# A change to a kernel

A Trainium2 kernel in raw Bass. Each change is traced through the code before it is run; then its result is given, and at the end why.

## The inputs

From the reference program:

~~~python
D_MODEL = 1024
BATCH = 1
SEQ = 512
DEPTH = 2
DEC_BATCH = 8
DEC_SEQ = 16
PAST_LEN = 1024
CHUNK = 64
N_EVEN = (DEPTH + 1) // 2
N_ODD = DEPTH // 2
H_A = 4
DK_A = 64
DV_A = 128
R_A = 16
GATE_NORM_A = 16.0
A_QK = H_A * DK_A
A_V = H_A * DV_A
H_B = 8
D_B = 64
B_W = H_B * D_B
BAND_CHUNKS = 8
WIN_B = BAND_CHUNKS * CHUNK
MAX_REL = 128
H_C = 16
D_C = 64
C_W = H_C * D_C
Q_BLOCK = 128
FOX_BIAS_INIT = 2.0
D_FF = 2816
EPS = 1e-6
E_IN = 2 * A_QK + 2 * A_V + R_A + 3 * B_W
O_IN = 3 * C_W + H_C
kernel_name = "hybrid_streaming_gla_band_fox_macaron"
_drawn_inputs = setup_inputs
def setup_inputs(seed: int = 0) -> dict:
    key = jax.random.key(seed)
    ks = iter(jax.random.split(key, 32))
    def nrm(shape, scale):
        return jax.random.normal(next(ks), shape, jnp.float32) * scale
    lb = min(WIN_B, PAST_LEN)
    return {
        "x_prompt": nrm((BATCH, SEQ, D_MODEL), 1.0),
        "x_sample": nrm((DEC_BATCH, DEC_SEQ, D_MODEL), 1.0),
        "state_gla": nrm((N_EVEN, DEC_BATCH, H_A, DK_A, DV_A), 0.5),
        "cache_band_k": nrm((N_EVEN, DEC_BATCH, lb, H_B, D_B), 1.0),
        "cache_band_v": nrm((N_EVEN, DEC_BATCH, lb, H_B, D_B), 1.0),
        "cache_fox_k": nrm((N_ODD, DEC_BATCH, PAST_LEN, H_C, D_C), 1.0),
        "cache_fox_v": nrm((N_ODD, DEC_BATCH, PAST_LEN, H_C, D_C), 1.0),
        "cache_fox_logf": jax.nn.log_sigmoid(FOX_BIAS_INIT + nrm((N_ODD, DEC_BATCH, PAST_LEN, H_C), 1.0)),
        "norm_g": 1.0 + nrm((DEPTH, 3, D_MODEL), 0.05),
        "ffn_w_gu": nrm((DEPTH, 2, D_MODEL, 2 * D_FF), D_MODEL ** -0.5),
        "ffn_w_down": nrm((DEPTH, 2, D_FF, D_MODEL), D_FF ** -0.5),
        "even_w_in": nrm((N_EVEN, D_MODEL, E_IN), D_MODEL ** -0.5),
        "gla_w_alpha_up": nrm((N_EVEN, R_A, A_QK), R_A ** -0.5),
        "gla_b_alpha": nrm((N_EVEN, A_QK), 0.1),
        "gla_norm_g": 1.0 + nrm((N_EVEN, DV_A), 0.05),
        "band_rel_bias": nrm((N_EVEN, H_B, 2 * MAX_REL + 1), 0.5),
        "even_w_out": nrm((N_EVEN, A_V + B_W, D_MODEL), (A_V + B_W) ** -0.5),
        "odd_w_in": nrm((N_ODD, D_MODEL, O_IN), D_MODEL ** -0.5),
        "fox_b_f": FOX_BIAS_INIT + nrm((N_ODD, H_C), 0.1),
        "odd_w_out": nrm((N_ODD, C_W, D_MODEL), C_W ** -0.5),
        "final_norm_g": 1.0 + nrm((D_MODEL,), 0.05),
    }
def setup_inputs(seed=0):
    import zlib
    import numpy as np
    out = dict(_drawn_inputs(seed))
    spreads = {}
    factors = {}
    for name, (base, spread) in spreads.items():
        noise = np.random.default_rng([zlib.crc32(name.encode()), seed]).standard_normal(out[name].shape)
        drawn = base * np.exp(spread * noise) if base else spread * noise
        out[name] = __import__('jax').numpy.asarray(drawn.astype(out[name].dtype))
    for name, factor in factors.items():
        out[name] = (out[name] * factor).astype(out[name].dtype)
    return out
~~~

## The kernel

This version passes the check below. Parts that the changes do not touch are left out, as marked.

~~~python
import numpy as np
import concourse.bass as bass
from concourse import mybir
from contextlib import ExitStack
F32 = mybir.dt.float32
F32R = mybir.dt.float32r
BF16 = mybir.dt.bfloat16
I32 = mybir.dt.int32
ALU = mybir.AluOpType
ACT = mybir.ActivationFunctionType
P = 128
D_MODEL, SEQ, DEC_BATCH, DEC_SEQ, PAST = 1024, 512, 8, 16, 1024
T = SEQ + DEC_BATCH * DEC_SEQ
TT = T // P
KT = D_MODEL // P
HALF = T // 2
D_FF = 2816
# ... lines 18 to 25 left out
SLAB = 16 * P
# ... lines 27 to 29 left out
FF_TILES = D_FF // P
GROUPS = ((0, 6), (6, 14), (14, 22))
FFN_SLABS = FF_TILES + KT * len(GROUPS)
# ... lines 33 to 40 stand in the diff
MIX_SLABS = 1 + IN_SLABS + TOK_SLABS + OUT_SLABS
IN_UNITS = 1 + 2 * IN_SLABS + 4 * TOK_SLABS
OUT_UNITS = KT
OWN_UNITS = {"even": {2: 2, 4: 2, 8: 2}, "odd": {4: 4, 6: 2}}
SQ_STEPS = KT + 1
def plan():
    out, slab, unit, norm, side = [], 0, 0, 0, 0
    for kind, index in (("ffn", 0), ("even", 0), ("ffn", 1), ("ffn", 2), ("odd", 0), ("ffn", 3)):
        out.append(dict(kind=kind, index=index, slab=slab, unit=unit, norm=norm, side=side,
# ... lines 50 to 55 left out
def trunk_program(nc, ins, outs):
    PLAN, _, UNITS, NORMS = plan()
# ... lines 58 to 76 left out
    first_squares = place("first_squares", [P, KT, T], F32, at_ffh[0])
# ... lines 78 to 81 left out
    wb_hi = place("wb_hi", [P, 8, BLOCK], F32R, at_w + 2 * SLAB * 4)
# ... lines 83 to 86 left out
    sq_sum = place("sq_sum", [P, T], F32, at_acc)
# ... lines 88 to 95 left out
    mean_model = const("mean_model", [P, 1])
# ... lines 97 to 135 left out
    arena = w_raw[:, :, :].rearrange("p s (b c) -> p (s b) c", c=BLOCK)
# ... lines 137 to 191 left out
    ps = ctx.enter_context(nc.psum_tensor("ps", [P, 8, 512], F32))
# ... lines 193 to 202 left out
    def row_of(t, j, lo=0, hi=None):
# ... lines 204 to 207 left out
    def sem(name):
        if name not in made:
            made[name] = ctx.enter_context(nc.semaphore(name))
        return made[name]
    x_loaded = [sem(f"x_loaded{i}") for i in range(KT // 2)]
    gains_loaded, consts_loaded = sem("gains_loaded"), sem("consts_loaded")
    raw_loaded = [sem("raw_loaded0"), sem("raw_loaded1")]
    hi_done, lo_done = sem("hi_done"), sem("lo_done")
    unit_ready, unit_free = sem("unit_ready"), sem("unit_free")
    silu_done, h_hi_done, h_lo_done = sem("silu_done"), sem("h_hi_done"), sem("h_lo_done")
    sq_done, acc_done = sem("sq_done"), sem("acc_done")
    rs_step, diag_done = sem("rs_step"), sem("diag_done")
    stats_ready, y_done, xn_hi_done, xn_lo_done = sem("stats_ready"), sem("y_done"), sem("xn_hi_done"), sem("xn_lo_done")
    prod_done, logit_done = sem("prod_done"), sem("logit_done")
    y_stored, masks_cast = sem("y_stored"), sem("masks_cast")
    plain_hi, sum_hi, plain_lo, sum_lo, sum_done = (
        sem(n) for n in ("plain_hi", "sum_hi", "plain_lo", "sum_lo", "sum_done"))
    product_done, first_copied, pair_hi, pair_lo, evicted, gate_ready = (
        sem(n) for n in ("product_done", "first_copied", "pair_hi", "pair_lo", "evicted", "gate_ready"))
    inv_ready, x_updated = sem("inv_ready"), sem("x_updated")
    xs_sum_hi, xs_sum_lo, squares_added = sem("xs_sum_hi"), sem("xs_sum_lo"), sem("squares_added")
    xs_sum, xs_hi_done, xs_lo_done, raw_first = sem("xs_sum"), sem("xs_hi_done"), sem("xs_lo_done"), sem("raw_first")
    def slab_src(ph, kind, s):
        k = ph["index"]
        mix = 0 if ph["kind"] == "even" else 1
# ... lines 233 to 236 left out
    for ph in PLAN:
# ... lines 238 to 260 left out
        for g_, (lo, hi) in enumerate(GROUPS):
# ... lines 262 to 298 left out
        last = None
# ... lines 300 to 351 left out
        for tt in range(TT):
# ... lines 353 to 358 left out
        for tt in range(TT):
# ... lines 360 to 367 left out
        for tt in range(TT):
# ... lines 369 to 384 left out
    def split_dve(dve, r, m, k0, side):
        hi, lo = xn[side]
# ... lines 387 to 390 left out
        nc.vector.scalar_tensor_tensor(out=row_of(lo, m), in0=row_of(x_res, m), scalar=g_col,
                                       in1=row_of(hi, m).bitcast(F32), op0=ALU.mult,
                                       op1=ALU.subtract).then_inc(xn_lo_done, 1)
    def add_dve(dve, m, q, u, coef):
        dve.wait_ge(unit_ready, q + 1)
        nc.vector.scalar_tensor_tensor(out=tile_of(x_res, m), in0=unit_ap(u), scalar=coef, in1=tile_of(x_res, m),
                                       op0=ALU.mult, op1=ALU.add).then_inc(unit_free, 1)
    def acc_dve(dve, m, u, sq_base):
        r_sq, r_acc = sq_base
        dve.wait_ge(sq_done, r_sq + m + 1)
        dve.wait_ge(acc_done, r_acc + 1 + m)
        nc.vector.tensor_tensor(out=sq_sum[:, :], in0=sq_sum[:, :], in1=gate[:, u % 2, :],
                                op=ALU.add).then_inc(acc_done, 1)
    def sq_act(act, m, u, sq_base):
# ... lines 405 to 410 left out
        nc.scalar.activation(gate[:, u % 2, :], row_of(x_res, m), ACT.Square).then_inc(sq_done, 1)
    def clear_sum(dve):
        nc.vector.memset(sq_sum[:, :], 0.0).then_inc(acc_done, 1)
    def up_at(ph, t):
        g_ = [lo <= t < hi for lo, hi in GROUPS].index(True)
        return ph["index"] * FF_TILES + t, ph["slab"] + t + KT * g_, g_
    def down_at(ph, g_):
        return ph["slab"] + GROUPS[g_][1] + KT * g_, ph["unit"] + KT * g_
    def slot_of(ph, name):
        return (SLOTS.index(name) + 4 * (ph["slab"] % 2)) % 8
    def at_x_sum(ph):
# ... lines 422 to 433 stand in the diff
        return arena[:, raw_block(n, name), :]
    def blocks(a, b):
        return arena[:, a:b + 1:b - a, :]
    OF_PRODUCT = {"P1": "A11", "P2": "A12", "P3": "S4", "P4": "A22", "P5": "S1", "P6": "S2", "P7": "S3"}
    IN_PRODUCT = {w: p for p, w in OF_PRODUCT.items()}
    def xs_of(ph, name):
        blocks, first = xs[ph["side"]]
        if name == "P5":
# ... lines 442 to 444 left out
    def g_of(ph, m, table=None):
        c = ph["norm"] * KT + m
        return (gains if table is None else table)[:, c:c + 1]
    def low_act(act, ph, m):
        (hi, lo), (t_hi, t_lo) = xs[ph["side"]]
        nc.scalar.activation(hi[:, 0, m, :], x_res[:, m, 0:HALF], ACT.Copy, scale=g_of(ph, m)).then_inc(xs_hi_done, 1)
        act.wait_ge(xs_sum, sum_before(ph, m) + 1)
        nc.scalar.activation(t_hi[:, m, :], x_diff(m), ACT.Copy, scale=g_of(ph, m)).then_inc(xs_hi_done, 1)
    def high_act(act, ph, m, scaled, lo_count):
# ... lines 454 to 459 left out
        nc.scalar.activation(scaled, x_res[:, m, :], ACT.Copy, scale=g_of(ph, m)).then_inc(xs_hi_done, 1)
        nc.scalar.activation(hi[:, 1:3, m - 4, :], halves(x_res[:, m, :]), ACT.Copy, scale=g_of(ph, m)
                             ).then_inc(xs_hi_done, 1)
    def sums_act(act, ph, m):
        hi = xs[ph["side"]][0][0]
        act.wait_ge(xs_sum, sum_before(ph, m) + 3)
        nc.scalar.activation(hi[:, 3:6, m - 4, :], x_sums[:, :, :], ACT.Copy).then_inc(xs_sum_hi, 1)
# ... lines 467 to 473 left out
        (hi, lo), (t_hi, t_lo) = xs[ph["side"]]
# ... lines 475 to 490 left out
        hi, lo = xs[ph["side"]][0]
# ... lines 492 to 494 left out
    def sums_dve(dve, ph, m, scaled):
        a, s0 = m - 4, sum_before(ph, m)
        if a:
            dve.wait_ge(xs_sum_lo, 4 * ph["index"] + a)
        else:
            dve.wait_ge(xs_lo_done, lo_before(ph, 4))
        nc.vector.scalar_tensor_tensor(out=x_sums[:, 0, :], in0=x_res[:, a, HALF:T],
                                       scalar=g_of(ph, a, minus_gains), in1=scaled[:, HALF:T],
                                       op0=ALU.mult, op1=ALU.add).then_inc(xs_sum, 1)
        dve.wait_ge(xs_sum, s0 + 1)
        nc.vector.scalar_tensor_tensor(out=x_sums[:, 1, :], in0=x_res[:, a, 0:HALF],
                                       scalar=g_of(ph, a), in1=x_sums[:, 0, :],
                                       op0=ALU.mult, op1=ALU.add).then_inc(xs_sum, 1)
        dve.wait_ge(xs_sum, s0 + 2)
        nc.vector.tensor_tensor(out=x_sums[:, 2, :], in0=scaled[:, 0:HALF], in1=x_sums[:, 1, :],
                                op=ALU.subtract).then_inc(xs_sum, 1)
    def sums_lo_dve(dve, ph, m):
        hi, lo = xs[ph["side"]][0]
        dve.wait_ge(xs_sum_hi, 4 * ph["index"] + m - 3)
        nc.vector.tensor_tensor(out=lo[:, 3:6, m - 4, :], in0=x_sums[:, :, :], in1=hi[:, 3:6, m - 4, :].bitcast(F32),
                                op=ALU.subtract).then_inc(xs_sum_lo, 1)
    def xs_wait(pe, ph, name, k):
        if name in ("P1", "P5"):
            pe.wait_ge(xs_lo_done, lo_before(ph, k) + (1 if name == "P1" else 2))
        elif name in ("P2", "P3"):
            pe.wait_ge(xs_lo_done, lo_before(ph, 4 + k) + 1)
        else:
            pe.wait_ge(xs_sum_lo, 4 * ph["index"] + k + 1)
    def sum_first(dve, ph, t):
        u, n, _ = up_at(ph, t)
# ... lines 525 to 528 left out
        nc.vector.tensor_tensor(out=arena[:, at_x_sum(ph), :], in0=raw_part(n, "A21"), in1=raw_part(n, "A22"),
                                op=ALU.add).then_inc(sum_done, 1)
    def sum_two(dve, ph, t):
        u, n, _ = up_at(ph, t)
        dve.wait_ge(sum_done, 3 * u + 1)
        if u:
            dve.wait_ge(sum_lo, 2 * u - 1)
        nc.vector.tensor_tensor(out=sum_yy[:, :, :], in0=blocks(raw_block(n, "A11"), at_x_sum(ph)),
                                in1=blocks(raw_block(n, "A21"), raw_block(n, "A11")),
                                op=ALU.subtract).then_inc(sum_done, 1)
    def sum_last(dve, ph, t):
        u, n, _ = up_at(ph, t)
        dve.wait_ge(sum_done, 3 * u + 2)
        if u:
            dve.wait_ge(sum_lo, 2 * u)
        nc.vector.tensor_tensor(out=arena[:, at_z_sum(ph), :], in0=raw_part(n, "A12"), in1=sum_yy[:, 1, :],
                                op=ALU.subtract).then_inc(sum_done, 1)
    def pair_hi_step(act, ph, t, used=None, count=0):
        u, n, _ = up_at(ph, t)
        act.wait_ge(sum_done, 3 * u + 1)
        if used is not None:
            act.wait_ge(used, count)
        nc.scalar.activation(wb_hi[:, slots_of(ph, "P2"), :], blocks(raw_block(n, "A12"), at_x_sum(ph)),
                             ACT.Copy).then_inc(pair_hi, 1)
    def pair_lo_step(dve, ph, t):
        u, n, _ = up_at(ph, t)
        two = slots_of(ph, "P2")
        dve.wait_ge(pair_hi, u + 1)
        nc.vector.tensor_tensor(out=wb_lo[:, two, :], in0=blocks(raw_block(n, "A12"), at_x_sum(ph)),
                                in1=wb_hi[:, two, :].bitcast(F32), op=ALU.subtract).then_inc(pair_lo, 1)
    def two_hi_step(act, ph, t, used=None, count=0):
        u, n, _ = up_at(ph, t)
        act.wait_ge(sum_done, 3 * u + 2)
        if used is not None:
            act.wait_ge(used, count)
        nc.scalar.activation(wb_hi[:, slots_of(ph, "P7"), :], sum_yy[:, :, :], ACT.Copy).then_inc(sum_hi, 1)
    def two_lo_step(dve, ph, t):
        u, n, _ = up_at(ph, t)
        two = slots_of(ph, "P7")
        dve.wait_ge(sum_hi, 2 * u + 1)
        nc.vector.tensor_tensor(out=wb_lo[:, two, :], in0=sum_yy[:, :, :],
                                in1=wb_hi[:, two, :].bitcast(F32), op=ALU.subtract).then_inc(sum_lo, 1)
    def last_hi_step(act, ph, t, used=None, count=0):
        u, n, _ = up_at(ph, t)
        act.wait_ge(sum_done, 3 * u + 3)
        if used is not None:
            act.wait_ge(used, count)
        nc.scalar.activation(wb_hi[:, slot_of(ph, "P3"), :], arena[:, at_z_sum(ph), :], ACT.Copy).then_inc(sum_hi, 1)
    def last_lo_step(dve, ph, t):
        u, n, _ = up_at(ph, t)
        slot = slot_of(ph, "P3")
        dve.wait_ge(sum_hi, 2 * u + 2)
        nc.vector.tensor_tensor(out=wb_lo[:, slot, :], in0=arena[:, at_z_sum(ph), :], in1=wb_hi[:, slot, :].bitcast(F32),
                                op=ALU.subtract).then_inc(sum_lo, 1)
    def plain_hi_step(act, ph, t, name, used=None, count=0, given=False):
        u, n, _ = up_at(ph, t)
        slot = slot_of(ph, IN_PRODUCT[name])
        if not given:
            act.wait_ge(raw_loaded[n % 2], RAW_COUNT[n])
        if used is not None:
            act.wait_ge(used, count)
        nc.scalar.activation(wb_hi[:, slot, :], raw_part(n, name), ACT.Copy).then_inc(plain_hi, 1)
    def plain_lo_step(pool, ph, t, name, at_count=0):
        u, n, _ = up_at(ph, t)
        slot = slot_of(ph, IN_PRODUCT[name])
        pool.wait_ge(plain_hi, 2 * u + (1 if name == "A11" else 2))
        if name == "A22":
            pool.wait_ge(sum_done, 3 * u + 3)
            pool.wait_ge(pair_lo, u + 1)
        if at_count:
            pool.wait_ge(product_done, at_count)
        nc.gpsimd.tensor_tensor(out=wb_lo[:, slot, :], in0=raw_part(n, name), in1=wb_hi[:, slot, :].bitcast(F32),
                                op=ALU.subtract).then_inc(lo_done if name == "A22" else plain_lo, 1)
    def tile_blocks_dve(dve, ph, t, m):
# ... lines 603 to 605 left out
        elif m == 6:
            sum_last(dve, ph, t)
            pair_lo_step(dve, ph, t)
# ... lines 609 to 617 stand in the diff
    def bank_of(name):
        return PRODUCTS.index(name)
    def bank_read(pe, u, name):
        if name == "P1":
            pe.wait_ge(first_copied, u + 1)
        else:
# ... lines 624 to 639 stand in the diff
        pe.wait_ge(diag_done, DIAG0[ph["norm"]] + TT)
        if part:
            pe.wait_ge(inv_ready, 2 * ph["index"] + 1)
        diag = DIAG[ph["side"]][:, spread_cols(part)]
        nc.tensor.matmul(ps[:, STATS_BANK, 0:diag.shape[1]], ones[:, :], diag, start=True, stop=True
                         ).then_inc(stats_spread, 1)
    def ffn_norm_dve(dve, ph):
        r = ph["norm"]
        dve.wait_ge(stats_ready, r + 1)
        rs_chain(dve, ps[:, STATS_BANK, 0:TT], 0, TT, RS_NORM0[r])
# ... lines 650 to 652 left out
        for tt in range(TT):
            nc.scalar.activation(DIAG[ph["side"]][:, tt * P:(tt + 1) * P], ident[:, :], ACT.Copy,
                                 scale=rs[1][:, tt:tt + 1]).then_inc(diag_done, 1)
    def ffn_inv_act(act, ph, part):
        act.wait_ge(stats_spread, 2 * ph["index"] + part + 1)
        cols = spread_cols(part)
        nc.scalar.activation(inv_rms[:, cols], ps[:, STATS_BANK, 0:cols.stop - cols.start], ACT.Copy
                             ).then_inc(inv_ready, 1)
    stats_spread = sem("stats_spread")
    def ffn_pe(pe, ph):
        h_hi, h_lo = hid[ph["side"]]
        def product(t, name):
            u, n, g_ = up_at(ph, t)
            first = t == 0
            w = OF_PRODUCT[name]
            if w == "A11":
                pe.wait_ge(plain_lo, u + 1)
            elif w == "A22":
                pe.wait_ge(lo_done, n + 1)
            elif w in ("A12", "S1"):
                pe.wait_ge(pair_lo, u + 1)
            else:
                pe.wait_ge(sum_lo, 2 * u + (2 if w == "S4" else 1))
            bank = bank_of(name)
            if t > GROUPS[g_][0]:
                bank_read(pe, u - 1, name)
            elif ph["unit"] + KT * g_:
                pe.wait_ge(unit_free, ph["unit"] + KT * g_ - 3 + bank // 2)
            x_hi, x_lo = xs_of(ph, name)
            slot = slot_of(ph, name)
            for k in range(4):
# ... lines 684 to 686 left out
                for i, (w_part, x_part) in enumerate(((wb_hi, x_hi), (wb_hi, x_lo), (wb_lo, x_hi))):
                    last = nc.tensor.matmul(ps[:, bank, 0:HALF], w_part[:, slot, cols], x_part[:, k, :],
                                            start=k == 0 and i == 0, stop=k == 3 and i == 2)
# ... lines 690 to 703 stand in the diff
            for d in range(KT):
                pe_slab_start(pe, n0 + d)
                if d < 4:
                    for name in PRODUCTS[2 * d:2 * d + 2]:
# ... lines 708 to 710 left out
                mm_tile((q0 + d) % 4, (n0 + d) % 2, 0, hi - lo, h_hi, h_lo,
                        (lambda k: pe.wait_ge(h_lo_done, hb + k + 1)) if d == 0 else None).then_inc(unit_ready, 1)
    def ffn_act(act, ph):
        h_hi, h_lo = hid[ph["side"]]
        f0 = ph["index"] * FF_TILES
        nxt = PLAN[PLAN.index(ph) + 1] if ph is not PLAN[-1] else None
        def gate_silu(t):
            u = f0 + t
            act.wait_ge(gate_ready, u + 1)
            nc.scalar.activation(gate[:, t % 2, :], gate[:, t % 2, :], ACT.Silu).then_inc(silu_done, 1)
        def hidden_hi(t, lo):
            act.wait_ge(prod_done, f0 + t + 1)
            nc.scalar.activation(h_hi[:, t - lo, :], prod[:, t % 2, :], ACT.Copy).then_inc(h_hi_done, 1)
        for g_, (lo, hi) in enumerate(GROUPS):
            n0, q0 = down_at(ph, g_)
            cols = (hi - lo) * P
# ... lines 727 to 765 stand in the diff
            r = ph["norm"] + 1
            follow = (nxt, 0) if last else (ph, hi)
            blocks = not last or (nxt is not None and nxt["kind"] == "ffn")
# ... lines 769 to 792 stand in the diff
        return unit_ready, ph["unit"] + KT * g_
    def ffn_pool(pool, ph):
        nxt = PLAN[PLAN.index(ph) + 1] if ph is not PLAN[-1] else None
        for g_, (lo, hi) in enumerate(GROUPS):
# ... lines 797 to 806 stand in the diff
                plain_lo_step(pool, ph, hi, "A11")
            elif nxt is not None and nxt["kind"] == "ffn":
                plain_lo_step(pool, nxt, 0, "A11")
            elif nxt is not None:
                lo_next(pool, nxt["slab"], nxt["slab"] % 2, KT * P)
    def cast_masks(dve):
        dve.wait_ge(consts_loaded, 16 * len(consts))
# ... lines 814 to 818 left out
        nc.vector.memset(own_head[0:64, 0:1], 1.0)
        nc.vector.memset(own_head[64:P, 1:2], 1.0).then_inc(masks_cast, 1)
# ... lines 821 to 833 stand in the diff
        f0 = ph["index"] * FF_TILES
        nxt = PLAN[PLAN.index(ph) + 1] if ph is not PLAN[-1] else None
# ... lines 836 to 840 left out
        def gate_part(t):
            u = f0 + t
            dve.wait_ge(evicted, 7 * u + (6 if t == hi_of(t) - 1 else 7))
            nc.vector.tensor_tensor(out=gate[:, t % 2, :], in0=gate[:, t % 2, :], in1=inv_rms[:, :],
                                    op=ALU.mult).then_inc(gate_ready, 1)
        def hi_of(t):
# ... lines 847 to 859 stand in the diff
        def hidden_lo(t, lo):
            dve.wait_ge(h_hi_done, f0 + t + 1)
            nc.vector.tensor_tensor(out=h_lo[:, t - lo, :], in0=prod[:, t % 2, :],
                                    in1=h_hi[:, t - lo, :].bitcast(F32), op=ALU.subtract).then_inc(h_lo_done, 1)
        def hidden(t):
            dve.wait_ge(evicted, 7 * (f0 + t) + 7)
            dve.wait_ge(silu_done, f0 + t + 1)
            nc.vector.tensor_tensor(out=prod[:, t % 2, :], in0=prod[:, t % 2, :], in1=gate[:, t % 2, :],
                                    op=ALU.mult).then_inc(prod_done, 1)
        for g_, (lo, hi) in enumerate(GROUPS):
            n0, q0 = down_at(ph, g_)
            if ph["index"] == 0 and g_ == 1:
                dve.wait_ge(masks_cast, 3)
# ... lines 873 to 913 stand in the diff
                                        in1=banks("P5", "P7"), op=ALU.add).then_inc(evicted, 2)
                dve.wait_ge(evicted, 7 * u + 4)
                nc.vector.tensor_tensor(out=rows[:, 2 * e + 5, :], in0=part[:, 1, :], in1=bank("P7"),
                                        op=ALU.add).then_inc(evicted, 1)
# ... lines 918 to 926 stand in the diff
            hidden(hi - 1)
            hidden_lo(hi - 1, lo)
            last = g_ == len(GROUPS) - 1
            r = ph["norm"] + 1
            follow = (nxt, 0) if last else (ph, hi)
            blocks = not last or (nxt is not None and nxt["kind"] == "ffn")
# ... lines 933 to 936 left out
            for d in range(KT):
                q = q0 + d
                dve.wait_ge(unit_ready, q + 1)
                if d:
                    dve.wait_ge(x_updated, KT * (3 * ph["index"] + g_) + d)
# ... lines 942 to 944 left out
                nc.vector.scalar_tensor_tensor(out=x_res[:, d, :], in0=prod[:, 1, :], scalar=0.5, in1=x_res[:, d, :],
                                               op0=ALU.mult, op1=ALU.add).then_inc(x_updated, 1)
                sq_base = (KT * r, SQ_STEPS * (r - 1))
                if last:
                    dve.wait_ge(x_updated, KT * (3 * ph["index"] + g_) + d + 1)
                if last and blocks:
                    if d < 4:
                        low_dve(dve, nxt, d)
# ... lines 953 to 960 stand in the diff
                        acc_dve(dve, d, d, sq_base)
                elif last:
                    if nxt is not None:
                        split_dve(dve, r, d, KT * SPLITS.index(nxt["norm"]), nxt["side"])
                    acc_dve(dve, d, d, sq_base)
# ... lines 966 to 975 stand in the diff
        n = ph["slab"]
# ... lines 977 to 984 left out
    def proj_pe(pe, ph, own):
# ... lines 986 to 990 left out
        mm_tile(q % 4, n0 % 2, 0, KT, x_hi, x_lo, lambda k: pe.wait_ge(xn_lo_done, KT * SPLITS.index(r) + k + 1)
                ).then_inc(unit_ready, 1)
        norm_stats(pe, r, q)
        n0, q0 = m["fm"]
        def tile(u, part, free):
            pe.wait_ge(unit_free, free)
            mm_tile((q0 + 2 * u + part) % 4, (n0 + u) % 2, part * KT, KT, x_hi, x_lo).then_inc(unit_ready, 1)
# ... lines 998 to 1004 left out
        for lo, hi in fm_runs(ph):
# ... lines 1006 to 1014 left out
        n0, q0 = m["tok"]
# ... lines 1016 to 1032 left out
    def out_pe(pe, ph, ready):
        n0, q0 = mix_at(ph)["out"]
        ready(pe)
        with pe.Fori(0, OUT_SLABS // 2) as i:
            for u in range(2):
                s = i * 2 + u
                pe_slab_start(pe, s + n0)
                for part in range(2):
                    pe.wait_ge(unit_free, s * 2 + (q0 + part - 3))
                    mm_tile((q0 + 2 * u + part) % 4, (n0 + u) % 2, part * KT, KT, *xn[ph["side"]]
                            ).then_inc(unit_ready, 1)
    def proj_act(act, ph, own):
        m = mix_at(ph)
        n0, q0 = m["small"]
        hi_next(0, 2, 0, n0, q0)
        n0, q0 = m["fm"]
# ... lines 1049 to 1053 left out
        n0, q0 = m["tok"]
# ... lines 1055 to 1060 left out
    def out_act(act, ph):
        n0, q0 = mix_at(ph)["out"]
        r = ph["norm"] + 1
        (band if ph["kind"] == "even" else fox).slab_space(act, (n0 + 1) % 2)
        nxt = PLAN[PLAN.index(ph) + 1]
# ... lines 1066 to 1083 stand in the diff
        lo_next(pool, n0 + 2, n0 % 2)
        with pool.Fori(0, (IN_SLABS + TOK_SLABS) // 2 - 1) as i:
# ... lines 1086 to 1094 left out
    def proj_dve(dve, ph, small, fm_tiles, tok_dst, own):
# ... lines 1096 to 1098 left out
        n0, q0 = m["fm"]
        for j, (dst, tile, scale) in enumerate(fm_tiles):
            own(j)
            q0 = fm_unit(ph, j // 2)
            dve.wait_ge(unit_ready, q0 + j + 1)
# ... lines 1104 to 1107 left out
        n0, q0 = m["tok"]
        for s in range(TOK_SLABS):
            dst = tok_dst(s)
            for tt in range(TT):
                dve.wait_ge(unit_ready, q0 + 4 * s + (1, 2, 4)[tt // 2])
# ... lines 1113 to 1116 left out
    def out_dve(dve, ph):
        n0, q0 = mix_at(ph)["out"]
        nxt = PLAN[PLAN.index(ph) + 1]
        r = nxt["norm"]
        clear_sum(dve)
        sq_base = (KT * r, SQ_STEPS * (r - 1))
        for m in range(KT):
# ... lines 1124 to 1126 left out
            if m < 4:
                low_dve(dve, nxt, m)
                if m < 3:
                    acc_dve(dve, m, m, sq_base)
# ... lines 1131 to 1143 stand in the diff
        act=("sE0", "sCa0 sCc0 E0 E1 E2 C0 E3 C1 sE1 sH0 E4 C2 sCa1 E5 C3 sCc1 E6 C4 E7 C5 C6 W C7 sE0+ sH1 H"),
        dve=("sM0", "M0 M1 R0 M2 R1 M3 sM1 sO0 R2 M4 R3 M5 sL0 R4 M6 R5 M7 R6 R7 sM0+ sO1 sL1 L"),
# ... lines 1146 to 1153 left out
    class Attention:
        def __init__(self, tag, pairs, cached, q, k, v, out0, out, masked, order, tiles, loads):
# ... lines 1156 to 1161 left out
            s = lambda n: sem(f"{tag}_{n}")
# ... lines 1163 to 1526 left out
        for tt in range(TT):
# ... lines 1528 to 1678 left out
        for tt in range(TT):
# ... lines 1680 to 1804 left out
    consts = [(ident, "ident"), (ones, "ones"), (mean_model, "mean_model"), (mean_head, "mean_head"),
# ... lines 1806 to 1823 left out
        for ph in PLAN:
# ... lines 1825 to 1895 left out
        for ph in PLAN:
# ... lines 1897 to 1912 left out
    def _(act):
        def square(m):
            nc.scalar.activation(first_squares[:, m, :], x_res[:, m, :], ACT.Square).then_inc(sq_done, 1)
        def high(m):
            act.wait_ge(x_loaded[m // 2], 16)
            high_act(act, PLAN[0], m, prod[:, m % 2, :], 0)
        act.wait_ge(gains_loaded, 16)
        for m in range(4):
            act.wait_ge(x_loaded[m // 2], 16)
            low_act(act, PLAN[0], m)
# ... lines 1923 to 1947 stand in the diff
            elif ph["kind"] == "even":
# ... lines 1949 to 1962 left out
    def _(dve):
# ... lines 1964 to 1973 left out
        def high(m):
            high_dve(dve, PLAN[0], m, prod[:, m % 2, :])
        def sums(m):
            sums_dve(dve, PLAN[0], m, prod[:, m % 2, :])
# ... lines 1978 to 1984 stand in the diff
        dve.wait_ge(x_loaded[3], 16)
# ... lines 1986 to 1995 stand in the diff
                ffn_dve(dve, ph)
            elif ph["kind"] == "even":
# ... lines 1998 to 2014 left out
            else:
                def take_logits(unit):
# ... lines 2017 to 2019 left out
                    nc.vector.tensor_scalar(out=logit[:, :], in0=logit[:, :], scalar1=bias_f[:, 0:1], scalar2=None,
                                            op0=ALU.add).then_inc(logit_done, 1)
# ... lines 2022 to 2032 left out
        for ph in PLAN:
# ... lines 2034 to 2147 left out
~~~

## The check

Each version is built for the chip and then run in the instruction-level simulator with its race detector on. The run must end, and the outputs must be finite and agree with the reference within bounds. A version can fail by a data race, a semaphore race, a deadlock, NaN or inf, wrong values, a read of memory that it has not written, or a refusal by the build. The simulator fills memory that was never written with NaN and refuses most reads of bytes that still belong to an earlier tile.

## Change 1, to the kernel above

~~~diff
--- before.py
+++ after.py
@@ -33,8 +33,8 @@
 FFN_UNITS = KT * len(GROUPS)
 BLOCK = 4 * P
 PRODUCTS = ("P1", "P5", "P2", "P6", "P7", "P3", "P4")
-SLOTS = ("P1", "P2", "P5", "X", "P7", "P6", "P4", "P3")
-AT_PRODUCT = {name: i + 1 for i, name in enumerate(PRODUCTS)}
+FIRST_PRODUCTS = ("P1", "P5", "P2", "P3", "P6", "P7", "P4")
+SLOTS = ("P1", "P2", "P5", "X", "P3", "P4", "P7", "P6")
 IN_SLABS = 8
 TOK_SLABS = 4
 OUT_SLABS = 4
@@ -422,12 +422,16 @@
         return 8 + slot_of(ph, "X")
     def at_z_sum(ph):
         return 16 + slot_of(ph, "X")
+    def order_of(t):
+        return FIRST_PRODUCTS if t == 0 else PRODUCTS
+    def done_at(ph, t, name):
+        return 7 * (ph["index"] * FF_TILES + t) + order_of(t).index(name) + 1
     def slots_of(ph, name):
         j = slot_of(ph, name)
         return slice(j, j + 2)
     def last_product_in(ph, n):
         slots = (0, 1) if n % 2 == 0 else (4, 5)
-        return max(AT_PRODUCT[p] for p in PRODUCTS if slot_of(ph, p) in slots)
+        return max(PRODUCTS.index(p) + 1 for p in PRODUCTS if slot_of(ph, p) in slots)
     def raw_block(n, name):
         return 4 * (n % 2) + ("A21", "A22", "A11", "A12").index(name)
     def raw_part(n, name):
@@ -609,9 +613,6 @@
     def first_blocks_act(act, ph, t, used, count):
         plain_hi_step(act, ph, t, "A11", used, count)
         pair_hi_step(act, ph, t, used, count)
-    def late_blocks_dve(dve, ph, t):
-        two_lo_step(dve, ph, t)
-        last_lo_step(dve, ph, t)
     STATS_BANK = 7
     DIAG = [place(f"diag_f{e}", [P, T], F32, at_ffh[e] + 14 * tile_b) for e in range(2)]
     READ_AT = {"P2": 2, "P6": 2, "P5": 4, "P7": 5, "P3": 7, "P4": 7}
@@ -624,16 +625,23 @@
             pe.wait_ge(evicted, 7 * u + READ_AT[name])
     def ffn_stats(pe, ph):
         r = ph["norm"]
-        if r == 0:
-            pe.wait_ge(consts_loaded, 16 * len(consts))
-            pe.wait_ge(squares_added, 3)
-        else:
+        if r:
             pe.wait_ge(acc_done, SQ_STEPS * r)
             pe.wait_ge(unit_free, ph["unit"])
+        else:
+            pe.wait_ge(squares_added, 2)
         for tt in range(TT):
             last = nc.tensor.matmul(ps[:, STATS_BANK, tt:tt + 1], sq_sum[:, tt * P:(tt + 1) * P], mean_model[:, :],
-                                    start=True, stop=True)
+                                    start=r > 0, stop=r > 0 or tt == TT - 1)
         last.then_inc(stats_ready, 1)
+    SQUARES_AT = {(0, "P1"): (0,), (0, "P5"): (1,), (0, "P2"): (2,), (0, "P3"): (3,)}
+    def first_stats(pe, m):
+        if m == 0:
+            pe.wait_ge(consts_loaded, 16 * len(consts))
+        pe.wait_ge(sq_done, m + 1)
+        for tt in range(TT):
+            nc.tensor.matmul(ps[:, STATS_BANK, tt:tt + 1], first_squares[:, m, tt * P:(tt + 1) * P],
+                             mean_model[:, :], start=m == 0 and tt == 0, stop=False)
     def spread_cols(part):
         return slice(0, 4 * P) if part == 0 else slice(4 * P, T)
     def ffn_spread(pe, ph, part):
@@ -690,14 +698,17 @@
             last.then_inc(product_done, 1)
         for g_, (lo, hi) in enumerate(GROUPS):
             for t in range(lo, hi):
-                for name in PRODUCTS:
+                for name in order_of(t):
                     product(t, name)
-                    if t == 0 and name == "P4":
+                    if (t, name) == ((0, "P4") if ph["norm"] else (1, "P2")):
                         ffn_stats(pe, ph)
-                    elif t == 1 and name == "P6":
+                    elif (t, name) == (1, "P4"):
                         ffn_spread(pe, ph, 0)
-                    elif t == 1 and name == "P3":
+                    elif (t, name) == (2, "P1"):
                         ffn_spread(pe, ph, 1)
+                    elif ph["norm"] == 0 and (t, name) in SQUARES_AT:
+                        for m in SQUARES_AT[t, name]:
+                            first_stats(pe, m)
             n0, q0 = down_at(ph, g_)
             u_last = up_at(ph, hi - 1)[0]
             hb = ph["index"] * FF_TILES + lo
@@ -727,39 +738,40 @@
             for t in range(lo, hi):
                 u = f0 + t
                 more = t + 1 < hi
+                if t == 2:
+                    ffn_inv_act(act, ph, 0)
                 plain_hi_step(act, ph, t, "A22", *(block_free(ph, g_) if t == lo else (product_done, 7 * u)))
-                if t == 2:
-                    hidden_hi(0, lo)
-                if t > lo and t != 1:
+                if t > lo and t > 2:
                     gate_silu(t - 1)
-                act.wait_ge(product_done, 7 * u + AT_PRODUCT["P1"])
+                act.wait_ge(product_done, done_at(ph, t, "P1"))
                 if u:
                     act.wait_ge(evicted, 7 * (u - 1) + 2)
                 if t == 0:
                     act.wait_ge(xs_sum_lo, 4 * (ph["index"] + 1))
                 nc.scalar.activation(part[:, 0, :], ps[:, bank_of("P1"), 0:HALF], ACT.Copy).then_inc(first_copied, 1)
+                if t == 2:
+                    ffn_inv_act(act, ph, 1)
                 if more:
-                    plain_hi_step(act, ph, t + 1, "A11", product_done, 7 * u + AT_PRODUCT["P1"])
-                if t > lo and t != 1:
+                    plain_hi_step(act, ph, t + 1, "A11", product_done, done_at(ph, t, "P1"))
+                if t == 2:
+                    gate_silu(0)
+                elif t > lo and t > 2:
                     hidden_hi(t - 1, lo)
                 if more:
-                    pair_hi_step(act, ph, t + 1, product_done, 7 * u + AT_PRODUCT["P2"])
+                    pair_hi_step(act, ph, t + 1, product_done, done_at(ph, t, "P2"))
                 else:
                     hi_slab(n0, cols, product_done, 7 * u + last_product_in(ph, n0))
                 if t == 1:
                     ffn_norm_act(act, ph)
+                elif t == 2:
+                    hidden_hi(0, lo)
+                    gate_silu(1)
+                    hidden_hi(1, lo)
                 if more:
-                    two_hi_step(act, ph, t + 1, product_done, 7 * u + AT_PRODUCT["P7"])
-                if t == 1:
-                    ffn_inv_act(act, ph, 0)
-                if more:
-                    last_hi_step(act, ph, t + 1, product_done, 7 * u + AT_PRODUCT["P3"])
+                    two_hi_step(act, ph, t + 1, product_done, done_at(ph, t, "P7"))
+                    last_hi_step(act, ph, t + 1, product_done, done_at(ph, t, "P3"))
                 else:
                     hi_slab(n0 + 1, cols, product_done, 7 * u + last_product_in(ph, n0 + 1))
-                if t == 1:
-                    ffn_inv_act(act, ph, 1)
-                    gate_silu(0)
-                elif not more:
                     gate_silu(t)
             hidden_hi(hi - 1, lo)
             last = g_ == len(GROUPS) - 1
@@ -769,24 +781,29 @@
             for d in range(KT):
                 if d < KT - 2:
                     hi_slab(n0 + d + 2, cols, unit_ready, q0 + d + 1)
-                elif blocks and d == KT - 1:
+                elif blocks and not last and d == KT - 1:
                     first_blocks_act(act, *follow, unit_ready, q0 + d)
                 elif not blocks and nxt is not None and d == KT - 2:
                     hi_slab(nxt["slab"], KT * P, unit_ready, q0 + d + 1)
                 if last:
                     act.wait_ge(x_updated, KT * (3 * ph["index"] + g_) + d + 1)
-                    if blocks and d < 4:
+                if last and blocks:
+                    if d < 4:
                         low_act(act, nxt, d)
-                    elif blocks:
+                    else:
                         high_act(act, nxt, d, prod[:, 0, :], lo_before(nxt, d))
-                if blocks and d == KT - 1:
+                        if d == KT - 2:
+                            first_blocks_act(act, *follow, unit_ready, q0 + KT - 1)
+                        elif d == KT - 1:
+                            last_hi_step(act, *follow, unit_ready, q0 + KT)
+                        sums_act(act, nxt, d)
+                elif blocks and d == KT - 1:
+                    two_hi_step(act, *follow, unit_ready, q0 + KT)
+                    last_hi_step(act, *follow, unit_ready, q0 + KT)
+                if last and blocks and d == KT - 1:
                     two_hi_step(act, *follow, unit_ready, q0 + KT)
                 if last:
-                    if blocks and d >= 4:
-                        sums_act(act, nxt, d)
                     sq_act(act, d, d % 2, (KT * r, SQ_STEPS * (r - 1)))
-                if blocks and d == KT - 1:
-                    last_hi_step(act, *follow, unit_ready, q0 + d)
     def block_free(ph, g_):
         if ph["unit"] + KT * g_ == 0:
             return None, 0
@@ -797,10 +814,9 @@
             n0, q0 = down_at(ph, g_)
             cols = (hi - lo) * P
             for t in range(lo, hi):
-                done = 7 * up_at(ph, t)[0]
-                plain_lo_step(pool, ph, t, "A22", done + AT_PRODUCT["P6"])
+                plain_lo_step(pool, ph, t, "A22", done_at(ph, t, "P6"))
                 if t + 1 < hi:
-                    plain_lo_step(pool, ph, t + 1, "A11", done + AT_PRODUCT["P7"])
+                    plain_lo_step(pool, ph, t + 1, "A11", done_at(ph, t, "P7"))
             for d in range(KT):
                 lo_next(pool, n0 + d, (n0 + d) % 2, cols)
             if g_ < len(GROUPS) - 1:
@@ -821,13 +837,10 @@
     def add_squares(dve):
         sq = first_squares
         dve.wait_ge(sq_done, KT)
-        nc.vector.tensor_tensor(out=sq[:, 0:4, :], in0=sq[:, 0:4, :], in1=sq[:, 4:8, :],
+        nc.vector.tensor_tensor(out=sq[:, 4:6, :], in0=sq[:, 4:6, :], in1=sq[:, 6:8, :],
                                 op=ALU.add).then_inc(squares_added, 1)
         dve.wait_ge(squares_added, 1)
-        nc.vector.tensor_tensor(out=sq[:, 0:2, :], in0=sq[:, 0:2, :], in1=sq[:, 2:4, :],
-                                op=ALU.add).then_inc(squares_added, 1)
-        dve.wait_ge(squares_added, 2)
-        nc.vector.tensor_tensor(out=sq_sum[:, :], in0=sq[:, 0, :], in1=sq[:, 1, :],
+        nc.vector.tensor_tensor(out=sq_sum[:, :], in0=sq[:, 4, :], in1=sq[:, 5, :],
                                 op=ALU.add).then_inc(squares_added, 1)
     def ffn_dve(dve, ph):
         h_hi, h_lo = hid[ph["side"]]
@@ -847,13 +860,13 @@
             return GROUPS[up_at(ph, t)[2]][1]
         def take_last_two(t):
             u, e = f0 + t, t % 2
-            dve.wait_ge(product_done, 7 * u + AT_PRODUCT["P4"])
+            dve.wait_ge(product_done, done_at(ph, t, "P4"))
             dve.wait_ge(evicted, 7 * u + 5)
             nc.vector.tensor_tensor(out=rows[:, 2 * e + 1:2 * e + 5:3, :], in0=part[:, 1:3, :], in1=banks("P3", "P4"),
                                     op=ALU.add).then_inc(evicted, 2)
         def take_last_apart(t, name):
             u, e = f0 + t, t % 2
-            dve.wait_ge(product_done, 7 * u + AT_PRODUCT[name])
+            dve.wait_ge(product_done, done_at(ph, t, name))
             dve.wait_ge(evicted, 7 * u + 5)
             dst, src = ((rows[:, 2 * e + 1, :], part[:, 1, :]) if name == "P3" else (rows[:, 2 * e + 4, :], part[:, 2, :]))
             nc.vector.tensor_tensor(out=dst, in0=src, in1=bank(name), op=ALU.add).then_inc(evicted, 1)
@@ -873,41 +886,48 @@
             for t in range(lo, hi):
                 u = f0 + t
                 more = t + 1 < hi
-                if t == 2:
-                    hidden(0)
                 if t > lo:
                     take_last_two(t - 1)
-                if t > lo and t != 1:
+                if t > lo and t > 2:
                     gate_part(t - 1)
                 if more:
                     sum_first(dve, ph, t + 1)
+                if t == 1 and ph["norm"]:
+                    ffn_norm_dve(dve, ph)
+                if more:
                     sum_two(dve, ph, t + 1)
-                if t == 1:
+                if t == 1 and not ph["norm"]:
                     ffn_norm_dve(dve, ph)
-                elif t > lo:
+                elif t == 2:
+                    dve.wait_ge(inv_ready, 2 * (ph["index"] + 1))
+                    gate_part(0)
+                elif t > lo and t > 2:
                     hidden(t - 1)
                 if more:
                     sum_last(dve, ph, t + 1)
                 if t == 2:
-                    hidden_lo(0, lo)
-                if t > lo and t != 1:
+                    hidden(0)
+                    gate_part(1)
+                if t > lo and t > 2:
                     hidden_lo(t - 1, lo)
                 if more:
                     pair_lo_step(dve, ph, t + 1)
-                if u == 0:
-                    add_squares(dve)
+                if t == 2:
+                    hidden_lo(0, lo)
+                    hidden(1)
+                    hidden_lo(1, lo)
                 if u >= 2:
                     dve.wait_ge(prod_done, u - 1)
                     dve.wait_ge(h_lo_done, u - 1)
                 if u:
                     dve.wait_ge(evicted, 7 * u)
                 dve.wait_ge(first_copied, u + 1)
-                dve.wait_ge(product_done, 7 * u + AT_PRODUCT["P6"])
+                dve.wait_ge(product_done, done_at(ph, t, "P6"))
                 e = t % 2
                 nc.vector.tensor_tensor(out=rows[:, 2 * e:2 * e + 5:4, :],
                                         in0=part[:, 0, :].unsqueeze(1).broadcast_to([P, 2, HALF]),
                                         in1=banks("P2", "P6"), op=ALU.add).then_inc(evicted, 2)
-                dve.wait_ge(product_done, 7 * u + AT_PRODUCT["P7"])
+                dve.wait_ge(product_done, done_at(ph, t, "P7"))
                 dve.wait_ge(evicted, 7 * u + 2)
                 nc.vector.tensor_tensor(out=part[:, 1:3, :],
                                         in0=rows[:, 2 * e + 4, :].unsqueeze(1).broadcast_to([P, 2, HALF]),
@@ -918,9 +938,8 @@
                 if more:
                     two_lo_step(dve, ph, t + 1)
                     last_lo_step(dve, ph, t + 1)
-                if t == 1:
-                    dve.wait_ge(inv_ready, 2 * (ph["index"] + 1))
-                    gate_part(0)
+                if u == 0:
+                    add_squares(dve)
             take_last_apart(hi - 1, "P3")
             gate_part(hi - 1)
             take_last_apart(hi - 1, "P4")
@@ -953,8 +972,10 @@
                     else:
                         if d > 4:
                             sums_lo_dve(dve, nxt, d - 1)
-                        if d > 0:
+                        if d <= 5:
                             acc_dve(dve, d - 1, d - 1, sq_base)
+                        if d == KT - 1:
+                            last_lo_step(dve, *follow)
                         high_dve(dve, nxt, d, prod[:, 0, :])
                         sums_dve(dve, nxt, d, prod[:, 0, :])
                     if d < 3:
@@ -966,10 +987,13 @@
                 if blocks:
                     tile_blocks_dve(dve, *follow, d)
                 if blocks and d == KT - 1:
-                    late_blocks_dve(dve, *follow)
+                    two_lo_step(dve, *follow)
                     if last:
                         sums_lo_dve(dve, nxt, d)
-                        acc_dve(dve, d, d, sq_base)
+                        for m in (5, 6, 7):
+                            acc_dve(dve, m, m, sq_base)
+                    else:
+                        last_lo_step(dve, *follow)
     SPLITS = [ph["norm"] for ph in PLAN if ph["kind"] != "ffn"]
     def mix_at(ph):
         q = ph["unit"]
@@ -1066,18 +1090,19 @@
         for m in range(KT):
             if m % 2 == 0 and m < KT - 2:
                 hi_next(0, 8, m // 2, n0, q0 + m)
-            if m == KT - 2:
-                first_blocks_act(act, nxt, 0, unit_ready, q0 + KT - 2)
-            elif m == KT - 1:
-                two_hi_step(act, nxt, 0, unit_ready, q0 + KT - 1)
+            if m == KT - 1:
+                last_hi_step(act, nxt, 0, unit_ready, q0 + KT - 1)
             act.wait_ge(unit_free, q0 + m + 1)
             if m < 4:
                 low_act(act, nxt, m)
             else:
                 high_act(act, nxt, m, prod[:, m % 2, :], lo_before(nxt, m) if m == 4 else 0)
+                if m == KT - 2:
+                    first_blocks_act(act, nxt, 0, unit_ready, q0 + KT - 2)
                 sums_act(act, nxt, m)
+            if m == KT - 1:
+                two_hi_step(act, nxt, 0, unit_ready, q0 + KT)
             sq_act(act, m, m % 2, (KT * r, SQ_STEPS * (r - 1)))
-        last_hi_step(act, nxt, 0, unit_ready, q0 + KT)
     def proj_pool(pool, ph):
         n0 = ph["slab"]
         lo_next(pool, n0 + 1, (n0 + 1) % 2)
@@ -1131,13 +1156,17 @@
             else:
                 if m > 4:
                     sums_lo_dve(dve, nxt, m - 1)
-                acc_dve(dve, m - 1, m - 1, sq_base)
+                if m <= 5:
+                    acc_dve(dve, m - 1, m - 1, sq_base)
+                if m == KT - 1:
+                    last_lo_step(dve, nxt, 0)
                 high_dve(dve, nxt, m, scaled)
                 sums_dve(dve, nxt, m, scaled)
             tile_blocks_dve(dve, nxt, 0, m)
-        late_blocks_dve(dve, nxt, 0)
+        two_lo_step(dve, nxt, 0)
         sums_lo_dve(dve, nxt, KT - 1)
-        acc_dve(dve, KT - 1, KT - 1, sq_base)
+        for m in (5, 6, 7):
+            acc_dve(dve, m, m, sq_base)
     BAND_ORDER = dict(
         pe=("sS0", "sTa0 S0 sTc0 sVa0 S1 sS1 T0 sVc0 T1 S2 sX0 sTa1 T2 V0 S3 T3 sTc1 sVa1 T4 sS0+ T5 V1 sVc1 T6 V2 sX1 "
                    "T7 V3"),
@@ -1923,25 +1952,27 @@
             if m == 0:
                 act.wait_ge(raw_first, 16)
                 plain_hi_step(act, PLAN[0], 0, "A11", given=True)
+            elif m == 2:
+                square(0)
+        square(1)
         act.wait_ge(raw_loaded[0], RAW_COUNT[0])
         pair_hi_step(act, PLAN[0], 0)
         high(4)
-        two_hi_step(act, PLAN[0], 0)
+        last_hi_step(act, PLAN[0], 0)
         high(5)
         sums_act(act, PLAN[0], 4)
-        last_hi_step(act, PLAN[0], 0)
-        square(0)
+        two_hi_step(act, PLAN[0], 0)
+        square(2)
         high(6)
         sums_act(act, PLAN[0], 5)
-        square(1)
-        square(2)
+        square(3)
         high(7)
         sums_act(act, PLAN[0], 6)
-        square(3)
         square(4)
+        square(5)
         sums_act(act, PLAN[0], 7)
-        for m in range(5, KT):
-            square(m)
+        square(6)
+        square(7)
         for ph in PLAN:
             if ph["kind"] == "ffn":
                 ffn_act(act, ph)
@@ -1978,7 +2009,7 @@
         dve.wait_ge(x_loaded[2], 16)
         high(4)
         sums(4)
-        two_lo_step(dve, PLAN[0], 0)
+        last_lo_step(dve, PLAN[0], 0)
         sums_lo_dve(dve, PLAN[0], 4)
         high(5)
         sums(5)
@@ -1986,10 +2017,10 @@
         high(6)
         sums_lo_dve(dve, PLAN[0], 5)
         sums(6)
-        last_lo_step(dve, PLAN[0], 0)
+        high(7)
         sums_lo_dve(dve, PLAN[0], 6)
-        high(7)
         sums(7)
+        two_lo_step(dve, PLAN[0], 0)
         sums_lo_dve(dve, PLAN[0], 7)
         for ph in PLAN:
             if ph["kind"] == "ffn":
~~~

### Trace

1. The hunks, in order.
 - Constants: `SLOTS` is permuted, `AT_PRODUCT` goes and `FIRST_PRODUCTS` comes (wb_hi/wb_lo slots, product order).
 - Helpers: `order_of` and `done_at` are added; `last_product_in` indexes `PRODUCTS` (product_done counts).
 - `late_blocks_dve` is removed.
 - `ffn_stats`, `SQUARES_AT`, `first_stats`: PSUM bank 7, first_squares, squares_added, sq_done.
 - `ffn_pe`: product order for t == 0 and new places for stats and spread.
 - `ffn_act`: inverse, silu and hidden work move; in the last down group `last_hi_step` comes before `two_hi_step` (sum_hi, xs_sum).
 - `ffn_pool`: waits written through `done_at`.
 - `add_squares`: two adds over squares 4 to 7.
 - `ffn_dve`: gate and hidden steps move; in the down loop `last_lo_step` precedes `high_dve` at d == 7; acc_dve is regrouped.
 - `out_act`, `out_dve`: the same reorder of last and two.
 - Start of ACT and DVE: last before two, squares spread out.

2. Slots. With an even slab, P1..P3 are: P1 0, P2 1, P5 2, X 3, P3 4, P4 5, P7 6, P6 7. `slots_of(ph, "P7")` is 6:8, and `two_hi_step` writes `sum_yy` there. `sum_two` makes row 0 as A11 - A21 and row 1 as X - A11; `OF_PRODUCT` gives P7 S3 and P6 S2, so the pair still follows P7, P6. With an odd slab P7 is at 2 and P6 at 3, also adjacent. For a later tile within a group, `two_hi_step` waits for P7 of the tile before; P6 precedes P7 in both orders, so both old slots have been read.

3. Statistics in phase 0. Does accumulation in bank 7 lose a column? `first_stats(0)` uses `start=m == 0 and tt == 0`. The Trainium skill's PSUM page says that the first-matmul flag clears the written-bits of the whole bank over the written quadrants, and that a later matmul without it overwrites where the bit is clear and adds where set. Column 0 is written with start. Columns 1 to 4 find clear bits and overwrite. Trips m = 1, 2, 3 add to all five. `ffn_stats` with r = 0 adds `sq_sum` with start False. The products use banks 0 to 6 through `bank_of`, so nothing else opens a group in bank 7 meanwhile. This closes.

4. Is the sum complete? `add_squares` forms sq4+sq6 and sq5+sq7, then adds the two into `sq_sum`; `squares_added` ends at 2, which `ffn_stats` waits for. Squares 0 to 3 go through PE, each after `pe.wait_ge(sq_done, m + 1)`, and ACT issues square(0) to square(7) in that order. All eight are counted once. `mean_model` is covered by the consts_loaded wait at m == 0.

5. Phase 0 cycles. PE issues `ffn_stats` at (1, "P2") and needs squares_added 2, which DVE gives at the end of its t = 0 trip, after evicting t = 0 products. DVE at t = 1 waits on stats_ready in `ffn_norm_dve`, ahead only of work for t = 2 and the eviction of t = 1. PE's products P1, P5 and P2 of t = 1 need operands and banks from t = 0, all given earlier. ACT then makes the diagonals after `pair_hi_step(2)`, and PE spreads at (1, "P4") and (2, "P1"). ACT's `ffn_inv_act(..., 1)` at t == 2 follows `first_copied`, which needs evicted 7*1 + 2, incremented in DVE's t = 1 trip. DVE's `inv_ready` wait is at t == 2. No cycle in these.

6. The semaphore shared by the two steps. The helpers, which the diff leaves alone, are:
 - `two_lo_step`: `dve.wait_ge(sum_hi, 2 * u + 1)`.
 - `last_lo_step`: `dve.wait_ge(sum_hi, 2 * u + 2)`.
 - `two_hi_step` and `last_hi_step` each end with `.then_inc(sum_hi, 1)`.
 For a tile u, sum_hi starts at 2u. After the reorder, `last_hi_step` brings 2u+1 and `two_hi_step` 2u+2. So is `last_lo_step` held until the later `two_hi_step` too? Yes, by these counts. What remains is whether `two_hi_step` can be reached while DVE stands there. Where DVE does pass, its following `two_lo_step` is safe, because DVE has already seen 2u+2.

7. Start, u = 0. ACT: high(4), `last_hi_step` (sum_hi 1), high(5), `sums_act(4)`, `two_hi_step` (sum_hi 2). DVE: high(4), sums(4), then `last_lo_step`, which waits for 2. `sums_act(4)` needs the three increments of sums(4), and these stand before `last_lo_step` on DVE. The start of `high_act` is left out, so any extra wait in high(5) is not visible; nothing printed makes it depend on a later DVE step. The start runs on the printed lines. PE's P3 (S4) waits `sum_lo` 2, both steps, which is late but correct.

8. Reuse of `sum_yy` after a reversed tile: `sum_two` for u = 1 waits `sum_lo` >= 1, now met by `last_lo_step` alone. It also waits `sum_done` 4, from `sum_first`, which DVE issues after `two_lo_step(0)`. The PSUM page states that the VectorE queue is strict FIFO, and its completion increments come from that later instruction. `two_lo_step` itself followed both ACT steps. The suspicion closes.

9. The even phase's output, into ffn 1, u = 22. PLAN is ffn 0, even 0, ffn 1, and `blocks` is False at the end of ffn 0, so this is the first crossing after the start. sum_hi is 44 on entry, since tiles 0 to 21 gave two each. ACT in `out_act`, m = 7:
 - `last_hi_step(act, nxt, 0, unit_ready, q0 + KT - 1)`: sum_hi 45.
 - `high_act(...)`.
 - `sums_act(act, nxt, m)`: `act.wait_ge(xs_sum, sum_before(ph, m) + 3)`.
 - only then `two_hi_step(act, nxt, 0, unit_ready, q0 + KT)`: sum_hi 46.
 DVE in `out_dve`, m = 7:
 - `sums_lo_dve(dve, nxt, 6)`.
 - `last_lo_step(dve, nxt, 0)`: waits sum_hi >= 2*22 + 2 = 46.
 - `high_dve`, then `sums_dve(dve, nxt, 7, scaled)`.

10. Could xs_sum reach `sum_before + 3` another way? `sums_dve` takes `s0 = sum_before(ph, m)`, and waits s0+1 after its first increment and s0+2 after its second. So the count entering m = 7 is s0 and the third increment of this very call is s0+3. All three stand behind `last_lo_step` on the DVE queue. ACT waits for s0+3; DVE waits for 46; 46 needs ACT to pass that wait. Only the two hi helpers are printed as raising sum_hi, both on ACT. The circle has no outside entry, on any schedule.

11. The end of ffn 1 into ffn 2 repeats it. At d = 7 ACT runs `high_act`, `last_hi_step`, `sums_act(act, nxt, d)`, and `two_hi_step` only afterwards; DVE runs `last_lo_step(dve, *follow)` before `sums_dve(dve, nxt, d, ...)`. With u = 44 DVE waits for 90 while ACT has given 89. Groups inside one phase keep two before last and `two_lo_step` before `last_lo_step`, so these do not stop.

12. Weighing. The slot permutation, PSUM accumulation and phase 0 counts close on the printed lines. The first certain fault is in step 9: the steps were swapped on both engines while the wait counts on sum_hi kept the old order, so ACT and DVE should wait on each other for ever at the output of the even phase. The forecast is a hang there. A race in an omitted line of the earlier phase is only a remote possibility.

Verdict before the run: it deadlocks (chance of passing: 3 in 100).

### Result

The version deadlocked.

~~~text
DeadlockException: Deadlock detected!
simulate(): machine quiescent with 19 timeline(s) still parked — deadlock:
  core 0 I-1375: parked on SemWait { wait: SyncWait { sync_type: semaphore, id: 127, ant_name: Some("plain_hi"), wait_mode: sem_ge_imm, wait_value: Some(46), wait_reg: None }, receive_overhead_ns: 8 }
  core 0 I-16982: parked on SemWait { wait: SyncWait { sync_type: semaphore, id: 145, ant_name: Some("xs_lo_done"), wait_mode: sem_ge_imm, wait_value: Some(24), wait_reg: None }, receive_overhead_ns: 29 }
  core 0 I-3263: parked on SemWait { wait: SyncWait { sync_type: semaphore, id: 143, ant_name: Some("xs_sum"), wait_mode: sem_ge_imm, wait_value: Some(33), wait_reg: None }, receive_overhead_ns: 8 }
  core 0 I-415: parked on SemWait { wait: SyncWait { sync_type: semaphore, id: 109, ant_name: Some("lo_done"), wait_mode: sem_ge_imm, wait_value: Some(64), wait_reg: None }, receive_overhead_ns: 0 }
  core 0 I-7504: parked on SemWait { wait: SyncWait { sync_type: semaphore, id: 128, ant_name: Some("sum_hi"), wait_mode: sem_ge_imm, wait_value: Some(46), wait_reg: None }, receive_overhead_ns: 7 }
[cut]
~~~

## Trying a fix

Step 9 found it: the message's `sum_hi` 46 is DVE's `last_lo_step`, its `xs_sum` 33 likely ACT's `sums_act`; the list is cut. Tile 0's counts can follow its reversed order, in `sum_lo`'s readers `product` and `sum_two` too; swapping the steps back would undo the change.

~~~diff
--- before.py
+++ after.py
@@ -537,5 +537,5 @@
         dve.wait_ge(sum_done, 3 * u + 1)
         if u:
-            dve.wait_ge(sum_lo, 2 * u - 1)
+            dve.wait_ge(sum_lo, 2 * u - (0 if t == 1 else 1))
         nc.vector.tensor_tensor(out=sum_yy[:, :, :], in0=blocks(raw_block(n, "A11"), at_x_sum(ph)),
                                 in1=blocks(raw_block(n, "A21"), raw_block(n, "A11")),
@@ -570,5 +570,5 @@
         u, n, _ = up_at(ph, t)
         two = slots_of(ph, "P7")
-        dve.wait_ge(sum_hi, 2 * u + 1)
+        dve.wait_ge(sum_hi, 2 * u + (2 if t == 0 else 1))
         nc.vector.tensor_tensor(out=wb_lo[:, two, :], in0=sum_yy[:, :, :],
                                 in1=wb_hi[:, two, :].bitcast(F32), op=ALU.subtract).then_inc(sum_lo, 1)
@@ -582,5 +582,5 @@
         u, n, _ = up_at(ph, t)
         slot = slot_of(ph, "P3")
-        dve.wait_ge(sum_hi, 2 * u + 2)
+        dve.wait_ge(sum_hi, 2 * u + (1 if t == 0 else 2))
         nc.vector.tensor_tensor(out=wb_lo[:, slot, :], in0=arena[:, at_z_sum(ph), :], in1=wb_hi[:, slot, :].bitcast(F32),
                                 op=ALU.subtract).then_inc(sum_lo, 1)
@@ -681,5 +681,5 @@
                 pe.wait_ge(pair_lo, u + 1)
             else:
-                pe.wait_ge(sum_lo, 2 * u + (2 if w == "S4" else 1))
+                pe.wait_ge(sum_lo, 2 * u + (2 if (w == "S4") != first else 1))
             bank = bank_of(name)
             if t > GROUPS[g_][0]:
~~~

At u = 22 `last_lo_step` now waits for 45, which ACT gives before `sums_act`, so `sums_dve` can run and 46 follows. PE's P3 of tile 0 starts on the first `sum_lo` count, while P6 and P7 need the second. `sum_two` of tile 1 waits for the later `two_lo_step`, already issued on DVE. Every phase enters tile 0 with last before two. The remaining risk is a race or stop at a crossing never reached before. Chance of passing: 85 in 100.

The patched version passed the check.

The run confirms that the recounted waits let all three crossings through, those of steps 9 and 11 and the odd phase's output into ffn 3, which uses the same `out_act` and `out_dve`, with no race reported; it was not run on a chip. The patch cures the fault and keeps last before two in every first tile, so the change gives up nothing. The hunks for `product` and `sum_two` were not tested alone: the old P3 wait was late but safe. The unchanged `2 * u` in `sum_last` fits either order. The `xs_sum` reading was a guess at the left-out `sum_before`.

## Why change 1 failed

The deciding rule comes from the code: one counter served two steps in a fixed order, and the order was swapped without the counts. The earlier kernel used the same counts, but issued `two_hi_step` first and at this crossing ran both low steps after the last `sums_dve`.

A chip would hang too, by the code: the skill pages name an unsatisfiable set of waits as a hang cause (not run).

The trace in hindsight. Step 9 decided it, with step 10 closing the circle. Step 5 is loose in one place: `take_last_two` evicts P3 and P4 of t = 0 only in the t = 1 trip, after `add_squares`. The result settles step 7's doubt: the start and the first ffn ran through, since the stop is at tile 22. Step 11's second stop, at u = 44, was never reached; the patched version has the same step order there but waits for 89, which ACT gives, so it does not have that fault. Step 7 rested on the left-out start of `high_act`, and step 10 on the left-out body of `sum_before`. Step 8's `sum_lo` >= 1 held through the `sum_done` wait on the later `sum_first`; the patched wait for 2 counts `two_lo_step` itself.

To carry over. When two steps that share one counting semaphore are swapped, recompute each wait's count under the new order, then check whether the increment it now needs stands behind a wait on the waiting engine.
